# A change to a kernel

A Trainium2 kernel in raw Bass. Each change is traced through the code before it is run; then its result is given, and at the end why.

## The inputs

From the reference program:

~~~python
D_MODEL = 1024
BATCH = 1
SEQ = 256
DEPTH = 2
EPS = 1e-6
D_FF = 2816
CONV_WIDTH = 4
D_RG = D_MODEL // 2
RG_BLOCKS = 8
RG_C = 8.0
ML_HEADS = 4
D_ML = D_MODEL // 2
ML_HEAD_DIM = D_ML // ML_HEADS
ML_CHUNK = 128
D_AB_IN = 2 * D_RG + 4 * D_ML + 2 * ML_HEADS
NSA_HEADS = 16
NSA_GROUPS = 4
NSA_HEAD_DIM = 64
NSA_KV = NSA_GROUPS * NSA_HEAD_DIM
NSA_WIDTH = NSA_HEADS * NSA_HEAD_DIM
CMP_BLOCK = 32
CMP_STRIDE = 16
CMP_HIDDEN = 256
SEL_BLOCK = 64
SEL_TOPN = 8
WINDOW = 256
NSA_QBLOCK = 64
NSA_BRANCHES = 3
D_NSA_IN = NSA_WIDTH + 6 * NSA_KV + NSA_BRANCHES * NSA_HEADS
FORCED_SCORE = 1e6
N_EVEN = (DEPTH + 1) // 2
N_ODD = DEPTH // 2
DEPTH_2 = 1
CTX_LEN = 256
GRID_W = 64
POOL_WINDOWS = (2, 4, 8, 16)
POOL_WIDTH = D_MODEL // 2
POOL_GROUP = POOL_WIDTH // len(POOL_WINDOWS)
RET_HEADS = 4
RET_DK = 128
RET_DV = 256
RET_CHUNK = 128
ROPE_BASE = 10000.0
QK_WIDTH = RET_HEADS * RET_DK
V_WIDTH = RET_HEADS * RET_DV
OFF_POOL = 0
OFF_Q = OFF_POOL + POOL_WIDTH
def setup_inputs(seed=0):
    out = dict(first_inputs(seed))
    for name, value in second_inputs(seed + 1).items():
        if name != "x":
            out[name + "_2"] = value
    return out
def setup_inputs(seed=0):
    import zlib
    import numpy as np
    out = dict(_drawn_inputs(seed))
    spreads = {}
    factors = {'rg_b_r': 27.541,
     'rg_b_i': 8.0,
     'ml_conv_b': 5.144,
     'ml_b_i': 64.0,
     'nsa_pe_k': 8.0,
     'nsa_k_b1': 39.263,
     'nsa_v_b1': 7.943,
     'nsa_b_gate': 4.309,
     'norm_mix_g_2': 7.103,
     'norm_ffn_g_2': 36.376,
     'pool_scale_2': 3.134,
     'ret_norm_g_2': 24.036,
     'final_g_2': 7.757}
    for name, (base, spread) in spreads.items():
        noise = np.random.default_rng([zlib.crc32(name.encode()), seed]).standard_normal(out[name].shape)
        drawn = base * np.exp(spread * noise) if base else spread * noise
        out[name] = __import__('jax').numpy.asarray(drawn.astype(out[name].dtype))
    for name, factor in factors.items():
        out[name] = (out[name] * factor).astype(out[name].dtype)
    return out
~~~

## The kernel

This version passes the check below. Parts that the changes do not touch are left out, as marked.

~~~python
import concourse.bass as bass
from concourse import mybir
import numpy as np
from contextlib import ExitStack
F32 = mybir.dt.float32
F32R = mybir.dt.float32r
F16 = mybir.dt.float16
U32 = mybir.dt.uint32
ALU = mybir.AluOpType
ACT = mybir.ActivationFunctionType
AX = mybir.AxisListType
P = 128
T = 256
TT = T // P
D = 1024
# ... lines 16 to 20 left out
TILE = 2048
# ... lines 22 to 49 left out
WHOLE = {*(G_QUERY - i for i in range(1, 5)), *(G_NSA + n for n in (5, 6, 7, 8)),
# ... lines 51 to 53 left out
        self.sem, self.base = sem, 0
    def at(self, n):
        return self.sem, n + self.base
# ... lines 57 to 63 left out
class Arena:
    def __init__(self, nc, tag, start, end):
        self.nc, self.tag, self.at, self.end = nc, tag, start, end
    def __call__(self, name, cols, parts=P, dt=F32):
        size = (cols * (2 if dt == F16 else 4) + 31) // 32 * 32
        t = self.nc.alloc_sbuf_tensor_at(f"{self.tag}_{name}", [parts, cols], dt, offset=self.at)
        self.at += size
        assert self.at <= self.end, (self.tag, name, self.at, self.end)
        return t[:, :]
# ... lines 73 to 78 left out
class Modulation:
    def __init__(self, kernel):
        self.k = kernel
        self.at = kernel.ring_end + 80384
# ... lines 83 to 85 left out
        self.pick = work("pick", 2)
        work = Arena(kernel.nc, "modcols", kernel.ring_end + 28 * 1024, kernel.ring_end + 72 * 1024)
        self.places = [work(f"w{i}", D) for i in range(SLOTS)]
        self.rows, self.spill = work("rows", 2 * D), work("spill", D)
# ... lines 90 to 98 left out
    def place(self, n):
# ... lines 100 to 102 left out
    def load_rows(self, sp, part):
        rows = self.cond_rows(part)
        if COLUMNS[part][0]:
            sp.wait_ge(*self.summed.at(self.sums(COLUMNS[part][0])))
        sp.dma_start(rows, self.k.dram["cond_rows"][:, 0:rows.shape[1]].partition_broadcast(P).rearrange("p a d -> p (a d)")
                     ).then_inc(self.rows_here.sem, 16)
    def make_rows(self, act, part):
        at = list(COLUMNS).index(part) + 1
        act.wait_ge(*self.rows_here.at(16 * at))
        self.k.nc.scalar.activation(self.cond_rows(part), self.cond_rows(part), ACT.Silu).then_inc(self.rows_made.sem, 1)
    def load_column(self, sp, n):
# ... lines 114 to 117 left out
        sp.dma_start(self.place(n), self.k.dram["ada_cols"][n]).then_inc(self.here[n % SLOTS].sem, 16)
    def column(self, dve, n, part):
        rows = self.cond_rows(part)
        if n == COLUMNS[part][0]:
            dve.wait_ge(*self.rows_made.at(list(COLUMNS).index(part) + 1))
# ... lines 123 to 132 left out
        self.condw, self.pick = kept[:, 0:32 * KD].rearrange("p (k s) -> p k s", s=32), kept[:, 32 * KD:]
# ... lines 134 to 152 left out
class Context:
# ... lines 154 to 158 left out
        self.rows = work("in", TT * D).rearrange("p (t d) -> p t d", t=TT)
# ... lines 160 to 162 left out
        work.at = kernel.ring_end + 80 * 1024
# ... lines 164 to 181 left out
    def scalar_rows(self, act):
        s_ = self.k.nc.scalar
# ... lines 184 to 188 left out
        s_.activation(self.ss, self.ss, ACT.Sqrt, scale=1.0 / D, bias=self.k.eps).then_inc(self.var.sem, 1)
# ... lines 190 to 192 left out
        v_, k = self.k.nc.vector, self.k
# ... lines 194 to 198 left out
        for n, (part, s, g) in enumerate(((1, 0, 6), (1, 1, 6), (4, 0, 7))):
# ... lines 200 to 221 left out
    def vector_columns(self, dve):
        v_, g = self.k.nc.vector, self.k
# ... lines 224 to 228 left out
        def lows(b):
            dve.wait_ge(*self.high.at(2 * b + 2))
            for k in (2 * b, 2 * b + 1):
                v_.tensor_tensor(self.hcT[1][:, k, :], self.turned_part(k), self.hcT[0][:, k, :].bitcast(F32), ALU.subtract
                                 ).then_inc(self.low.sem, 1)
# ... lines 234 to 239 left out
class Kernel:
# ... lines 241 to 246 left out
        self.high = rings("high", SPLIT * TILE, dt=F32R)
        self.low = rings("low", SPLIT * TILE, dt=F32R)
# ... lines 249 to 264 left out
        self.banks = self.ctx.enter_context(nc.psum_tensor("bank", [P, 8 * 512], F32))
# ... lines 266 to 269 left out
        self.retired, self.blocks, self.update, self.closing = [], ExitStack(), None, None
# ... lines 271 to 314 left out
        at = (n - N_TILES + 4) % RAW * TILE
        return self.raw[:, at:at + TILE]
    def parts(self, n):
        at = (self.highs(n) - (N_TILES - len(WHOLE)) + 1) % SPLIT * TILE
# ... lines 319 to 324 left out
    def before(self, n):
        split = [i for i in range(self.first, n) if i not in WHOLE]
# ... lines 327 to 353 left out
        cut = slice(0, self.width(n))
        self.nc.scalar.activation(self.parts(n)[0][:, cut], self.raw_slot(n)[:, cut], ACT.Copy).then_inc(self.high_done.sem, 1)
    def make_lows(self, pool, used_end):
        end = min(used_end + SPLIT, self.first + self.tiles)
        def low(n, loop=0):
# ... lines 359 to 418 left out
        v_ = self.nc.vector
# ... lines 420 to 537 left out
        nc, ps = self.nc, self.psum
# ... lines 539 to 584 left out
    def ffn(self, g0, gain, part, beside=None, skip=0, early=None):
        nc, ps = self.nc, self.psum
        v_, s_ = nc.vector, nc.scalar
# ... lines 588 to 600 left out
        N = FFN_GROUPS
# ... lines 602 to 608 left out
        bank = lambda i, up: ps[2 * (i % 2) + up]
# ... lines 610 to 635 left out
        def _(pe):
            def gate_up(i, second, loop):
# ... lines 638 to 641 left out
                high, low = self.parts(n)
# ... lines 643 to 659 left out
            def down(i, loop, start, stop):
                n = tile_d(i)
                self.need(pe, n, 3 * loop)
                high, low = self.parts(n)
# ... lines 664 to 755 left out
        def _(dve):
            if first:
                link = Chain(dve, self.dve_chain)
                def weights(i, k):
                    high, low = self.parts(g0 + i)
# ... lines 761 to 767 left out
                for k in range(KD):
                    weights(k // 4, k % 4)
                    dve.wait_ge(*self.xhigh.at(k + 1))
                    v_.scalar_tensor_tensor(self.xT[1][:, k, :], self.x[:, k, :], gain[:, k:k + 1],
                                            self.xT[0][:, k, :].bitcast(F32), ALU.mult, ALU.subtract).then_inc(self.xlow.sem, 1)
# ... lines 773 to 789 left out
            def step(i, loop=0):
# ... lines 791 to 798 left out
                v_.tensor_tensor(h[1], pair(i, 1), h[0].bitcast(F32), ALU.subtract).then_inc(hlow.sem, 1)
# ... lines 800 to 826 left out
        self.update, self.closing = ("half", 4, None), tile_d(N - 1)
    def ring_tile(self, pe, g0, t, half=False):
        if half and g0 + t not in self.waited:
            self.need_half(pe, g0 + t)
        elif g0 + t not in self.waited:
# ... lines 832 to 906 left out
        s_, y = self.nc.scalar, self.lam_work[0]
# ... lines 908 to 912 left out
    def prepare_vector(self, dve):
        v_, link = self.nc.vector, Chain(dve, self.dve_chain)
# ... lines 915 to 919 left out
        v_.scalar_tensor_tensor(y, s1, -1.0, mx, ALU.mult, ALU.subtract).then_inc(self.lam1.sem, 1)
        dve.wait_ge(*self.wsplit.at(1))
        v_.tensor_tensor(self.wif_parts[1], self.wif, self.wif_parts[0].bitcast(F32), ALU.subtract).then_inc(self.wsplit.sem, 1)
    def prepare_vector_later(self, dve, group):
        v_, link = self.nc.vector, Chain(dve, self.dve_chain)
# ... lines 925 to 936 left out
    def ab(self):
        nc, ps, G = self.nc, self.psum, G_AB
        v_, s_ = nc.vector, nc.scalar
# ... lines 940 to 949 left out
        work.at = self.constants_end
# ... lines 951 to 966 left out
        def over(name, at, n, parts=P, dt=F32):
# ... lines 968 to 980 left out
        done, freed, tapped, conv, z, ifs, rows, silus, gelu = self.counters(
            "ab_done", "ab_freed", "ab_tapped", "ab_conv", "ab_padded", "ab_if", "ab_rows", "ab_silu", "ab_gelu")
# ... lines 983 to 991 left out
        bank = lambda n: ps[BANK[n]]
# ... lines 993 to 1004 left out
        def _(pool):
            g_ = nc.gpsimd
            pool.wait_ge(*mod.summed.at(mod.sums(COLUMNS["1A"][-1] + 1)))
            g_.memset(xa[:, :, 0:3], 0.0).then_inc(z.sem, 1)
            g_.memset(qk[:, :, 0:3], 0.0).then_inc(z.sem, 1)
            g_.memset(v1[:, :, :, 128:129], 1.0).then_inc(z.sem, 1)
            g_.memset(ones, 1.0).then_inc(z.sem, 1)
            self.make_lows(pool, G + AB_RG + 1 - SPLIT)
            pool.wait_ge(*xch.at(1))
            g_.tensor_tensor(xc_parts[1], xc, xc_parts[0].bitcast(F32), ALU.subtract).then_inc(xcl.sem, 1)
# ... lines 1015 to 1252 left out
        def _(dve):
# ... lines 1254 to 1288 left out
            v_.scalar_tensor_tensor(ex, mnP, 2.0, fr, ALU.mult, ALU.subtract).then_inc(r1.sem, 1)
# ... lines 1290 to 1300 left out
            v_.tensor_tensor(mn, cumP, ex, ALU.subtract).then_inc(r4.sem, 1)
# ... lines 1302 to 1350 left out
            v_.tensor_tensor(yA[1], r, yA[0].bitcast(F32), ALU.subtract).then_inc(ydone.sem, 1)
# ... lines 1352 to 1368 left out
        self.update, self.closing = ("one", 4, None), G + AB_OUT[3]
# ... lines 1370 to 1385 left out
    def nsa(self):
        nc, ps, G = self.nc, self.psum, G_NSA
        v_, s_ = nc.vector, nc.scalar
# ... lines 1389 to 1395 left out
        work.at = self.nsa_small_end
# ... lines 1397 to 1432 left out
        bank = lambda n: ps[BANK[n]]
        before = lambda n: max([m for m in range(n) if BANK[m] == BANK[n]], default=-1)
# ... lines 1435 to 1440 left out
        def _(pool):
            g_ = nc.gpsimd
            pool.wait_ge(*self.added.at(KD))
            self.clear_retired()
            g_.memset(causal[:, P:T], 0.0).then_inc(z.sem, 1)
            for i in range(2):
                g_.memset(XP[i][1][:, 64, :], 0.0).then_inc(z.sem, 1)
                g_.memset(hid[i].rearrange("p c g n -> p (c g n)"), 0.0).then_inc(z.sem, 1)
            g_.memset(kbd.rearrange("p a b n -> p (a b n)"), 0.0).then_inc(z.sem, 1)
# ... lines 1450 to 1705 left out
        def _(dve):
# ... lines 1707 to 1709 left out
            v_.tensor_tensor(gw_parts[1], gw, gw_parts[0].bitcast(F32), ALU.subtract).then_inc(gsplit.sem, 1)
# ... lines 1711 to 1755 left out
            v_.tensor_tensor(flat, flat, mx.unsqueeze(2).to_broadcast([P, 32, 16]), ALU.subtract).then_inc(mxs.sem, 1)
# ... lines 1757 to 1786 left out
            def o_low(j):
                dve.wait_ge(*ohigh.at(2 * j + 2))
                for k in (2 * j, 2 * j + 1):
                    v_.tensor_tensor(self.xT[1][:, k, :], ps[j][:, (k % 2) * T:(k % 2 + 1) * T],
                                     self.xT[0][:, k, :].bitcast(F32), ALU.subtract).then_inc(olow.sem, 1)
# ... lines 1792 to 1814 left out
        self.update, self.closing = ("one", 4, None), G + 17
# ... lines 1816 to 1820 left out
        v_ = self.nc.vector
# ... lines 1822 to 1830 left out
        v_ = self.nc.vector
# ... lines 1832 to 1843 left out
    def second(self):
        nc, ps, G = self.nc, self.psum, G_SECOND
        v_, s_ = nc.vector, nc.scalar
# ... lines 1847 to 1849 left out
        def at(name, kb, cols, dt=F32):
            return Arena(nc, f"mix2_{name}", self.ring_end + 1024 * kb - 64 * (kb >= 16), self.keep)(name, cols, dt=dt)
# ... lines 1852 to 1875 left out
        S = at("S", 72, 2048).rearrange("p (s h e) -> p s h e", s=2, h=4)
# ... lines 1877 to 1885 left out
        both, shaped, lgy, lge, lgr = self.counters("s2_root_both", "s2_shaped", "s2_lgy", "s2_lge", "s2_lg")
# ... lines 1887 to 1907 left out
        def _(pe):
            def unit(n):
                v, b, who = units[n]
                if n == 0:
                    pe.wait_ge(*c.low.at(4))
                if n >= 2:
                    pe.wait_ge(*freed.at(2 * n - 2))
                self.moving_cols(pe, [ps[(2 * n + t) % 4][:, :] for t in range(TT)], G, 2 * v, hcT if who == "c" else self.xT,
                                 done, n + 1 == NU or units[n + 1][0] != v, {0: c.low, FIRST_X: self.xlow}.get(n),
# ... lines 1917 to 2030 left out
        def _(act):
# ... lines 2032 to 2034 left out
            def evict(n):
                v, b, who = units[n]
                for t in range(TT):
# ... lines 2038 to 2041 left out
                    elif b == 1:
                        ins = s_.activation(qkn[:, t, 0:512], src, ACT.Copy)
                    elif b == 2:
# ... lines 2045 to 2065 left out
            s_.activation(R2, R2, ACT.Sqrt, scale=1.0 / D, bias=self.eps).then_inc(self.var.sem, 1)
# ... lines 2067 to 2167 left out
        def _(dve):
# ... lines 2169 to 2181 left out
            def low(k):
                dve.wait_ge(*self.xhigh.at(k + 1))
                v_.scalar_tensor_tensor(self.xT[1][:, k, :], sq[:, k, :], self.modT[:, k, 0:1], self.xT[0][:, k, :].bitcast(F32),
                                        ALU.add, ALU.subtract).then_inc(self.xlow.sem, 1)
            for k in range(KD):
                v_.scalar_tensor_tensor(sq[:, k, :], self.x[:, k, :], self.gA[:, 3, k:k + 1], R2, ALU.mult, ALU.mult
                                        ).then_inc(shaped.sem, 1)
                if k:
                    low(k - 1)
            low(KD - 1)
# ... lines 2192 to 2194 left out
            v_.scalar_tensor_tensor(y, s1, -1.0, mx, ALU.mult, ALU.subtract).then_inc(lgy.sem, 1)
# ... lines 2196 to 2207 left out
            for t in range(TT):
# ... lines 2209 to 2214 left out
                v_.tensor_tensor(lo, ra, rb, ALU.subtract)
# ... lines 2216 to 2255 left out
            for t in range(TT):
                for h in range(4):
                    n = 4 * t + h
                    last = v_.tensor_scalar(yv[:, t, h, :], yv[:, t, h, :], mv[:, n, 0:1], mv[:, n, 1:2], ALU.subtract, ALU.mult)
            last.then_inc(yn.sem, 1)
            for g in range(4):
                dve.wait_ge(*phigh.at(2 * (g // 2) + 2))
                v_.scalar_tensor_tensor(mT[1][:, g, :], ps[6 + g // 2][:, (g % 2) * T:(g % 2 + 1) * T], pscale[:, g:g + 1],
                                        mT[0][:, g, :].bitcast(F32), ALU.mult, ALU.subtract).then_inc(plow.sem, 1)
            dve.wait_ge(*gfree.at(8))
            def retained_low(b):
                dve.wait_ge(*rhigh.at(2 * b + 2))
                for k in (2 * b, 2 * b + 1):
                    v_.tensor_tensor(rT[1][:, k, :], ps[4 + b][:, (k % 2) * T:(k % 2 + 1) * T], rT[0][:, k, :].bitcast(F32),
                                     ALU.subtract).then_inc(rlow.sem, 1)
# ... lines 2271 to 2283 left out
            def merged_low(b):
                dve.wait_ge(*mhigh.at(b + 1))
                v_.tensor_tensor(two(mgT[1], b), ps[b][:, :], two(mgT[0], b).bitcast(F32), ALU.subtract).then_inc(mlow.sem, 2)
# ... lines 2287 to 2301 left out
        self.update, self.closing = ("gate", 4, self.modT[:, 16:24, 0]), G + OUT + 3
    def peer(self):
        nc, ps, G, mod = self.nc, self.psum, G_PEER, self.modulation
        v_, s_, g_ = nc.vector, nc.scalar, nc.gpsimd
        self.begin_stage()
        N = PEER_KEYS
        N0, EXP_AT, TURN_AT, GATE_AT = 39, 32, 36, 104
        DENSE, PICKED, CHUNK = 192, 64, 8
        QUADS = DENSE // 4
        PICKS = PEER_HEADS * PEER_TOPK // 2
        a_at = self.keep - N * T * 4 + 2048
        side = Arena(nc, "peerS", self.base, self.base + 4 * TILE * 4)
        high = side("high", 2 * D, dt=F32R).rearrange("p (s n) -> p s n", s=2)
# ... lines 2315 to 2321 stand in the diff
        SCALE, LOW_ACT = 2.0 ** 14, 3
        GA = side("GA", 3 * 2 * DENSE, dt=F32R).rearrange("p (b t) -> p b t", b=3)
        iota = side("iota", P)
        cell = lambda n: GA[:, n % 3, :]
        MAIN_HIGH, PACKED, MAIN_LOW = slice(0, P), slice(P, 2 * P), slice(2 * P, 3 * P)
        after = Arena(nc, "peerA", a_at, self.keep)
        A = after("A", N * DENSE).rearrange("p (n t) -> p n t", t=DENSE)
        rows = [after(f"row{i}", D) for i in range(4)]
        raw_more = [after(f"raw{i}", D) for i in range(2)]
        after.at = self.ring_end + 32 * 1024 + 46 * 1024 + 64
# ... lines 2332 to 2337 left out
        last_tile = Arena(nc, "peerL", a_at, self.keep)("last", 2 * D, dt=F32R).rearrange("p (s n) -> p s n", s=2)
        last_raw = Arena(nc, "peerLR", a_at + 8192, self.keep)("raw", 2 * D).rearrange("p (s n) -> p s n", s=2)
# ... lines 2340 to 2345 left out
        def raw_of(m):
            if m >= 2 * N - 2:
# ... lines 2348 to 2354 stand in the diff
        small = at("small", 12, 32)
        jot_, bias = small[:, 0:16], small[:, 16:24]
        xs = at("xs", 16, KD * T).rearrange("p (k t) -> p k t", k=KD)
        qT = at("qT", 16, 16 * T).rearrange("p (c t) -> p c t", c=16)
        rank = Arena(nc, "peerR", self.ring_end + 32 * 1024, self.ring_end + 32 * 1024 + 46 * 1024 + 64)
# ... lines 2360 to 2375 left out
        stored, here_iota, here_final, gate_made = self.counters("out_written", "pr_iota", "pr_final_g", "pr_gate_made")
# ... lines 2377 to 2384 left out
        made_high, made_low, used = self.counters("ex_high", "ex_low", "ex_used")
        low_right, low_left = self.counters("ex_low_right", "ex_low_left")
        SHARED, FIRST_PICK, LAST_PICK = N + 2, 8, 120
        pick_at = lambda i: FIRST_PICK + 7 * i // 4
        picks_at = lambda n: [i for i in range(PICKS) if pick_at(i) == n]
        rows_at = lambda n: [i for i in range(PICKS) if pick_at(i) - 5 == n]
        def places_at(n):
            first = {3: range(0, 4), 4: range(4, 8)}
# ... lines 2393 to 2399 stand in the diff
            if h:
                return low_right.at(m - SHARED + 1)
            mine = sum(left_on_dve(i) for i in range(SHARED, m + 1))
            return low_left.at(mine) if left_on_dve(m) else made_low.at(2 * SHARED + m - SHARED + 1 - mine)
# ... lines 2404 to 2408 left out
        gelued, upmult = self.counters("ex_gelu", "ex_up_weighted")
        wrows, wmm, wcopied, wmult = self.counters("w_rows", "w_product", "w_copied", "w_multiplied")
        whit, wlow, wpart = self.counters("w_hit", "w_low_rows", "w_low_part")
        gah, gal, gr, gc = self.counters("ex_ga_high", "ex_ga_low", "ex_gate_row", "ex_gate")
# ... lines 2413 to 2422 left out
        x_rows = self.x.rearrange("p k t -> p (k t)").rearrange("p (t d) -> p t d", t=TT)
        X_AT = 108
# ... lines 2425 to 2431 stand in the diff
        hits = [ps[4 + i][:, :].rearrange("p (j n) -> p j n", j=4) for i in range(2)]
        counts = ps[6][:, 0:P]
        jot_bank = ps[7][:, 0:16]
        gain_bank = ps[0][:, :]
        def weighted(n):
            return min(max(8 * ((n - N0) // 2), 0), DENSE)
        @self.block.sync
        def _(sp):
# ... lines 2440 to 2445 left out
            for m in range(2 * N):
                if m in (2 * N - 24, 2 * N - 18):
                    last = 2 * N - 2 if m == 2 * N - 24 else 2 * N - 1
                    sp.wait_ge(*gal.at(12))
                    sp.dma_start(raw_of(last), experts[last % N, :, D:]).then_inc(loaded[6 + last % 2].sem, 16)
# ... lines 2451 to 2456 left out
                if before >= 0 and not DEEP + 3 <= m < DEEP + 6:
                    if before >= SHARED:
                        sp.wait_ge(*low_made(before, 0))
                    sp.wait_ge(*low_made(before, 1))
                half = slice(0, D) if m < N else slice(D, 2 * D)
                sp.dma_start(raw_of(m), experts[m % N, :, half]).then_inc(loaded[raw_place(m)[0]].sem, 16)
# ... lines 2463 to 2469 left out
                if m == N + 16:
                    sp.wait_ge(*gc.at(2))
                    sp.dma_start(final, self.dram["final_g"].partition_broadcast(P).rearrange("p a d -> p (a d)")
                                 ).then_inc(here_final.sem, 16)
# ... lines 2474 to 2479 left out
        def _(pool):
            for m in range(2 * N):
                for h in range(2):
# ... lines 2483 to 2489 stand in the diff
                if m < N:
                    continue
# ... lines 2492 to 2495 left out
                for i in places_at(m - N):
                    if i >= 16 and i % 8 == 0:
                        pool.wait_ge(*shared.at(i // 8))
                    g_.indirect_dma_start(acts[:, i:i + 1], None, aside.rearrange("p n (t o) -> (p n t) o", o=1),
                                          bass.IndirectOffsetOnAxis(place_of[:, i:i + 1], 0)).then_inc(acts_here[i // 8 % 2].sem, 16)
                for i in rows_at(m - N):
                    if i >= 4:
                        pool.wait_ge(*row_used.at(i - 3))
                    g_.indirect_dma_start(rows[i % 4], None, experts.rearrange("n p (h d) -> (n p h) d", h=2),
                                          bass.IndirectOffsetOnAxis(row_of[:, i:i + 1], 0)).then_inc(row_here[i % 4].sem, 16)
            pool.wait_ge(*here_final.at(16))
            for i, t in enumerate(ORDER):
                pool.wait_ge(*tailed.at(2 * i + 1))
                g_.tensor_tensor(xt[:, t, 0, :], xt[:, t, 0, :], final[:, 0:512], ALU.mult).then_inc(finaled.sem, 1)
        @self.block.tensor
        def _(pe):
# ... lines 2512 to 2521 left out
            def up(n, halves=range(2)):
                if n >= 2:
                    pe.wait_ge(*gelued.at(n - 1))
                    if weighted(n - 2):
                        pe.wait_ge(*upmult.at(n - 3 - N0))
                for h in halves:
                    pe.wait_ge(*low_made(n, h))
                    for k in range(4 * h, 4 * h + 4):
                        last = self.product(ps[n % 2][:, 0:T], [u[:, n % 2, k * P:(k + 1) * P] for u in (high, low)],
                                            [x[:, k, :] for x in self.xT], k == 0, k == KD - 1)
                    last.then_inc(used.sem, 1)
# ... lines 2533 to 2544 left out
            def down(n):
                m = N + n
                pe.wait_ge(*gal.at(n + 1))
                for h in range(2):
                    pe.wait_ge(*low_made(m, h))
                    main(n, h, n == 0, False)
                    packed(n, h, n == 0, False).then_inc(used.sem, 1)
            def main(n, h, start, stop):
                return self.product(ps[4 + h][:, :], [cell(n)[:, part] for part in (MAIN_HIGH, MAIN_LOW)],
                                    [halves_of(N + n, i)[:, h * 512:(h + 1) * 512] for i in range(2)], start, stop)
            def packed(n, h, start, stop):
                for i in range(2):
                    last = nc.tensor.matmul(ps[6 + h][:, :], cell(n)[:, PACKED], halves_of(N + n, i)[:, h * 512:(h + 1) * 512],
# ... lines 2558 to 2594 left out
            for n in range(N):
# ... lines 2596 to 2608 left out
                if N0 <= n < N0 + QUADS:
                    if n == N0:
                        pe.wait_ge(*tk5.at(3))
                    if (n - N0) % 2:
                        quad(n - N0 - 1)
                        quad(n - N0)
# ... lines 2615 to 2619 left out
                if n == X_AT:
# ... lines 2621 to 2625 left out
                    pe.wait_ge(*gc.at(2))
# ... lines 2627 to 2630 left out
            for t in ORDER:
                for h in range(2):
                    for n in (N - 3, N - 2, N - 1):
                        if t == 1:
                            if h == 0:
                                pe.wait_ge(*gal.at(n + 1))
# ... lines 2637 to 2640 left out
        def _(act):
# ... lines 2642 to 2646 left out
                                  ACT.Copy).then_inc(sfree.sem, 1)
            def split(m, h):
# ... lines 2649 to 2656 stand in the diff
                m = 2 * N - 1
                act.wait_ge(*tile_here(m))
                for h in range(2):
                    cut = slice(h * 512, (h + 1) * 512)
                    s_.activation(halves_of(m, 0)[:, cut], raw_of(m)[:, cut], ACT.Copy).then_inc(last_high.sem, 1)
            def gelu(n):
                act.wait_ge(*used.at(2 * n + 2))
# ... lines 2664 to 2666 left out
                if w < DENSE:
                    s_.activation(A[:, n, w:], ps[n % 2][:, w:DENSE], ACT.Gelu)
# ... lines 2669 to 2671 left out
                s_.activation(apart[:, c % 2, n % CHUNK, :], ps[n % 2][:, DENSE:T], ACT.Gelu).then_inc(gelued.sem, 1)
            def copy_weights(q):
                act.wait_ge(*wmm.at(q + 1))
                n = N0 + 2 * (q // 2) + 2
                s_.activation(A[:, n:, 4 * q:4 * q + 4],
# ... lines 2677 to 2684 left out
            def split_weighted(n):
                if n >= N:
                    return
                if n >= 3:
# ... lines 2689 to 2695 stand in the diff
            self.root_act(act, 4)
            act.wait_ge(*self.released_at(G + 1))
# ... lines 2698 to 2704 left out
            for n in range(16):
# ... lines 2706 to 2714 left out
                if n == 13:
                    self.need(act, G_QUERY + 4)
                    for h in range(2):
                        split(0, h)
                if n == 14:
                    for h in range(2):
                        split(1, h)
            scores_out(3)
            split(2, 0)
            for n in range(N):
                gelu(n)
                split(n + 2, 1)
                if n == N0 - 1:
# ... lines 2728 to 2730 left out
                if N0 <= n < N0 + QUADS and (n - N0) % 2:
                    q = n - N0
# ... lines 2733 to 2740 left out
                if n == GATE_AT:
                    act.wait_ge(*gr.at(1))
                    for b in range(2):
                        s_.activation(g2[:, b * 512:(b + 1) * 512], ps[2 + b][:, :], ACT.Copy).then_inc(gc.sem, 1)
                if n == N - 3:
                    act.wait_ge(*wmult.at(QUADS))
# ... lines 2747 to 2757 stand in the diff
                    act.wait_ge(*row_used.at(PICKS))
                    s_.activation(rows[0][PICKED:, :], picked_sum[0:PICKED, :], ACT.Copy).then_inc(moved_up.sem, 1)
# ... lines 2760 to 2763 left out
            def square(i):
                t, cut = PIECES[i]
                act.wait_ge(*weighed.at(i + 1))
                s_.activation(spill[:, cut], x_rows[:, t, cut], ACT.Square, scale=1.0 / 32,
# ... lines 2768 to 2788 left out
        def _(dve):
# ... lines 2790 to 2834 left out
            def weigh_up(n):
# ... lines 2836 to 2838 left out
                v_.tensor_tensor(A[:, n, 0:w], ps[n % 2][:, 0:w], A[:, n, 0:w], ALU.mult).then_inc(upmult.sem, 1)
            def weigh_stored(q):
                n = N0 + 2 * (q // 2) + 2
                dve.wait_ge(*wcopied.at(q + 1))
                dve.wait_ge(*gelued.at(n))
                a = A[:, 0:n, 4 * q:4 * q + 4]
# ... lines 2845 to 2849 left out
            def x_low(k):
                dve.wait_ge(*xhigh.at(k + 1))
                v_.scalar_tensor_tensor(self.xT[1][:, k, :], xs[:, k, :], self.modT[:, 24 + k, 0:1],
                                        self.xT[0][:, k, :].bitcast(F32), ALU.add, ALU.subtract).then_inc(xlow.sem, 1)
# ... lines 2854 to 2866 left out
            for b in range(4):
# ... lines 2868 to 2874 left out
                if b == 3:
                    for t in range(TT):
                        sums = best.rearrange("p (b t h) k -> p t b h k", b=4, t=TT)[:, t]
                        v_.tensor_tensor(weight[:, 8 * t:8 * t + 8].rearrange("p (b h) k -> p b h k", b=4), sums,
                                         sums[:, :, :, 0:1].to_broadcast([P, 4, 2, 16]), ALU.subtract).then_inc(tk1.sem, 1)
# ... lines 2880 to 2888 left out
                for part, (which, out) in enumerate(((hi, i1), (lo, i2))):
                    link(v_.tensor_tensor(eq, which[:, r].unsqueeze(3).to_broadcast([P, 4, 16, 16]), jot_there if b else jot,
                                          ALU.is_equal))
                    link(v_.tensor_tensor(eq, eq, ids[:, r, part, :].unsqueeze(2).to_broadcast([P, 4, 16, 16]), ALU.mult))
# ... lines 2893 to 2905 left out
            v_.tensor_tensor(GL, GT, GH, ALU.subtract).then_inc(wpart.sem, 1)
# ... lines 2907 to 2909 left out
            for q in range(4):
                unit_rows(q)
# ... lines 2912 to 2918 stand in the diff
                    weigh_up(n)
                if n == N - 3:
                    split_low(0)
                    split_low(1)
                q = n - N0
# ... lines 2924 to 2926 left out
                elif q and q + 3 < QUADS:
# ... lines 2928 to 2932 left out
                        for h in range(2):
                            v_.tensor_copy(xt[:, t, h, :], ps[4 + 2 * t + h][:, :]).then_inc(xcopied.sem, 1)
# ... lines 2935 to 2941 stand in the diff
                dve.wait_ge(*acts_here[j % 2].at(128 * (j // 2 + 1)))
                v_.tensor_tensor(share[:, cut], share[:, cut], acts[:, cut], ALU.mult).then_inc(shared.sem, 1)
                dve.wait_ge(*shared.at(j + 2))
            def pick(i):
                if i % 8 == 0:
                    share_acts(i // 8)
                dve.wait_ge(*row_here[i % 4].at(16 * (i // 4 + 1)))
                if i == 0:
                    ins = v_.tensor_scalar(picked_sum, rows[0], share[:, 0:1], None, ALU.mult)
                else:
                    dve.wait_ge(*row_used.at(i))
                    ins = v_.scalar_tensor_tensor(picked_sum, rows[i % 4], share[:, i:i + 1], picked_sum, ALU.mult, ALU.add)
# ... lines 2954 to 2965 stand in the diff
                    v_.tensor_tensor(both_halves, both_halves, rows[0][PICKED:, :], ALU.add).then_inc(folded.sem, 1)
                if n == LAST_PICK + 4:
                    dve.wait_ge(*folded.at(1))
                    v_.tensor_tensor(both_halves, both_halves, g2[PICKED:, :], ALU.mult).then_inc(folded.sem, 1)
                if n == LAST_PICK + 5:
                    dve.wait_ge(*folded.at(2))
                    v_.tensor_tensor(x_rows[PICKED:, 1, :], both_halves, x_rows[PICKED:, 1, :], ALU.add).then_inc(folded.sem, 1)
                if n == N - 10:
                    for h in range(2):
                        m, cut = 2 * N - 1, slice(h * 512, (h + 1) * 512)
# ... lines 2976 to 2985 stand in the diff
                dve.wait_ge(*banked.at(2 * ORDER.index(t) + h + 1))
                if t:
                    dve.wait_ge(*moved_up.at(h + 2))
                    link(v_.tensor_tensor(o, o, rows[1][tokens, h * 512:(h + 1) * 512], ALU.add))
                link(v_.tensor_tensor(o, o, g2[tokens, h * 512:(h + 1) * 512], ALU.mult))
                for piece, cut in PIECES:
                    if piece == t and cut.start // 512 == h:
                        w = x_rows[tokens, t, cut]
# ... lines 2994 to 3003 left out
            def low_half(i):
                t = ORDER[i]
                dve.wait_ge(*root2.at(i + 1))
                v_.reciprocal(rstd[:, i:i + 1], rstd[:, i:i + 1]).then_inc(inverted.sem, 1)
# ... lines 3008 to 3013 stand in the diff
            summed_up(0, 0)
# ... lines 3015 to 3019 left out
def build(nc, dram, out, first=0, tiles=N_TILES):
# ... lines 3021 to 3023 left out
    with k.ctx:
        k.start()
        k.ffn(G_FFN1A, 0, "1A")
        k.ab()
        k.end_stage()
        k.ffn(G_FFN2A, 2, "2A")
# ... lines 3030 to 3042 left out
def rows_tiles(w):
    r = w.shape[0] // 256
    return [w[256 * i:256 * (i + 1)].reshape(2, P, D).transpose(1, 0, 2).reshape(P, TILE) for i in range(r)]
# ... lines 3046 to 3053 left out
        both = np.concatenate([w_gu[:, 256 * i:256 * (i + 1)], w_gu[:, D_FF + 256 * i:D_FF + 256 * (i + 1)]], 1)
# ... lines 3055 to 3072 left out
def layout(x, ffn1_norm, ffn1_w_gu, ffn1_w_down, mix_norm, ffn2_norm, ffn2_w_gu, ffn2_w_down, ab_w_in,
# ... lines 3074 to 3082 left out
    for i, part in enumerate((0, 1, 4, 5, 6, 7, 2, 3)):
        ab_tiles[AB_IN[i]] = cols_block(ab, 256 * part, 256)
# ... lines 3085 to 3093 left out
    part = lambda i: nsa[:, 1024 + 256 * i:1024 + 256 * (i + 1)]
# ... lines 3095 to 3097 left out
    n_tiles = [cols_block(part(kv), 0, 256) for kv in (0, 1)]
    n_tiles += q_tiles[:3] + [w1_tiles[kv][half] for half in range(2) for kv in range(2)] + q_tiles[3:]
    n_tiles += [cols_block(part(2), 0, 256), cols_block(part(4), 0, 256)]
    n_tiles += tiles_of(cols_block(np.concatenate([part(3), part(5)], 1), 0, 512))
# ... lines 3102 to 3119 left out
    v = peer_v_2[0].reshape(P, P, D)
    experts = np.concatenate([u.transpose(1, 3, 2, 0).reshape(P, P, D), v.transpose(1, 0, 2)], 2)
# ... lines 3122 to 3152 left out
    rows = T // 64
# ... lines 3154 to 3170 left out
    return dict(
# ... lines 3172 to 3176 left out
        ada_cols=ada_w_2[0][:, :5 * D].T.reshape(40, P, D), cond_rows=np.concatenate([c_2[0], c_ctx_2])[None],
# ... lines 3178 to 3181 left out
OUT_SHAPE = (1, T, D)
# ... lines 3183 to 3196 left out
~~~

## The check

Each version is built for the chip and then run in the instruction-level simulator with its race detector on. The run must end, and the outputs must be finite and agree with the reference within bounds. A version can fail by a data race, a semaphore race, a deadlock, NaN or inf, wrong values, a read of memory that it has not written, or a refusal by the build. The simulator fills memory that was never written with NaN and refuses most reads of bytes that still belong to an earlier tile.

## Change 1, to the kernel above

~~~diff
--- before.py
+++ after.py
@@ -2315,7 +2315,10 @@
         low = side("low", 2 * D, dt=F32R).rearrange("p (s n) -> p s n", s=2)
         g2 = Arena(nc, "peerG2", side.at, a_at)("g2", D)
         units_at = side.at
-        O1, O2 = side("O1", 16 * P), side("O2", 16 * P)
+        O1 = side("O1", 16 * P)
+        third = Arena(nc, "peerS3", side.at, a_at)
+        third = [third(n, D, dt=F32R) for n in ("high", "low")]
+        side.at += 16 * P * 4
         side = Arena(nc, "peerS2", side.at, a_at)
         xraw = side("raw", 3 * D).rearrange("p (s n) -> p s n", s=3)
         GT, I1T, I2T = (side(n, T) for n in ("GT", "I1T", "I2T"))
@@ -2348,7 +2351,12 @@
                 return last_raw[:, m % 2, :]
             s = raw_place(m)[0]
             return xraw[:, s, :] if s < 3 else raw_more[s - 3]
-        halves_of = lambda m, part: last_tile[:, part, :] if m == 2 * N - 1 else (high, low)[part][:, m % 2, :]
+        def halves_of(m, part):
+            if m == 2 * N - 1:
+                return last_tile[:, part, :]
+            place = m % 2 if m < N else (m - N) % 3
+            return third[part] if place == 2 else (high, low)[part][:, place, :]
+        raw_cell = lambda n: ps[n % 2 + (2 if n < 2 else 0)][:, 0:DENSE]
         at = lambda name, kb, cols: Arena(nc, f"peerT_{name}", self.ring_end + 1024 * kb - 64 * (kb >= 16), self.keep)(name, cols)
         keys = at("keys", 0, TILE)
         mod.rows = [at(f"row{i}", 8 + 2 * i, 512) for i in range(2)]
@@ -2393,7 +2401,7 @@
             return first.get(n, [i for i in range(8, PICKS) if pick_at(i - 8) - 1 == n])
         def left_on_dve(m):
             n = m - N
-            return m >= SHARED and (n < FIRST_PICK or n < LAST_PICK and (n - FIRST_PICK) % 7 in (4, 6))
+            return m >= SHARED and (n < FIRST_PICK or n < LAST_PICK and (n - FIRST_PICK) % 7 in (2, 4, 6))
         def low_made(m, h):
             if m < SHARED:
                 return made_low.at(2 * m + h + 1)
@@ -2425,7 +2433,7 @@
         squares, rstd = self.stat[:, 16:21], self.stat[:, 21:23]
         PIECES = [(1, slice(0, 512)), (1, slice(512, 1024)), (0, slice(0, 512)), (0, slice(512, 768)), (0, slice(768, 1024))]
         ORDER = (1, 0)
-        final, spill = O1[:, D:2 * D], O2[:, 0:1024]
+        final, spill = O1[:, D:2 * D], rows[2]
         units = Arena(nc, "peerU", units_at, units_at + 4 * TILE * 2)
         uhigh, ulow, ucol = (units(n, 16 * P, dt=F16).rearrange("p (q n) -> p q n", q=16) for n in ("high", "low", "col"))
         GL, GH = units("GL", T), units("GH", T, dt=F16)
@@ -2483,7 +2491,7 @@
                     if m < 2 * N - 1 and not (m >= SHARED and (h or left_on_dve(m))):
                         cut = slice(h * 512, (h + 1) * 512)
                         pool.wait_ge(*made_high.at(2 * m + h + 1))
-                        g_.tensor_tensor(low[:, m % 2, cut], raw_of(m)[:, cut], high[:, m % 2, cut].bitcast(F32),
+                        g_.tensor_tensor(halves_of(m, 1)[:, cut], raw_of(m)[:, cut], halves_of(m, 0)[:, cut].bitcast(F32),
                                          ALU.subtract).then_inc(made_low.sem, 1)
                 if m == 8:
                     g_.iota(token[:, 0:1].bitcast(U32), [[1, 1]], base=0, channel_multiplier=1).then_inc(counted.sem, 1)
@@ -2649,8 +2657,8 @@
                 if m >= 2 * N - 1:
                     return
                 act.wait_ge(*tile_here(m))
-                if m >= 2:
-                    act.wait_ge(*used.at(2 * (m - 2) + h + 1))
+                if m >= 2 and m != N + 2:
+                    act.wait_ge(*used.at(2 * (m - (2 if m < N + 2 else 3)) + h + 1))
                 cut = slice(h * 512, (h + 1) * 512)
                 s_.activation(halves_of(m, 0)[:, cut], raw_of(m)[:, cut], ACT.Copy).then_inc(made_high.sem, 1)
             def split_last():
@@ -2689,7 +2697,12 @@
                     act.wait_ge(*used.at(2 * N + 2 * (n - 3) + 2))
                 if weighted(n):
                     act.wait_ge(*upmult.at(n - N0 - 1))
-                s_.activation(cell(n)[:, 0:DENSE], A[:, n, :], ACT.Copy).then_inc(gah.sem, 1)
+                s_.activation(cell(n)[:, 0:DENSE], A[:, n, :], ACT.Copy)
+                if n in (2, 3):
+                    act.wait_ge(*upmult.at(N - N0 - 2))
+                elif n >= 4:
+                    act.wait_ge(*gal.at(n - 1))
+                s_.activation(raw_cell(n), A[:, n, :], ACT.Copy).then_inc(gah.sem, 1)
             for i in range(4):
                 act.wait_ge(*self.added.at(2 * i + 2))
                 s_.activation(xs[:, 2 * i:2 * i + 2, :], self.x[:, 2 * i:2 * i + 2, :], ACT.Square).then_inc(self.squared.sem, 1)
@@ -2747,11 +2760,13 @@
                     split_weighted(0)
                     split_weighted(1)
                 split(n + 3, 0)
+            split(N + 2, 1)
+            split(N + 3, 0)
             for n in range(N):
                 if n < N - 3:
                     split_weighted(n + 2)
-                split(N + n + 2, 1)
-                split(N + n + 3, 0)
+                split(N + n + 3, 1)
+                split(N + n + 4, 0)
                 if n == N - 4:
                     split_weighted(N - 1)
                 if n == LAST_PICK + 1:
@@ -2912,7 +2927,7 @@
             def split_low(n):
                 dve.wait_ge(*gah.at(n + 1))
                 for place, tokens in ((slice(DENSE, 2 * P), slice(P, DENSE)), (MAIN_LOW, MAIN_HIGH)):
-                    last = v_.tensor_tensor(cell(n)[:, place], A[:, n, tokens], cell(n)[:, tokens].bitcast(F32), ALU.subtract)
+                    last = v_.tensor_tensor(cell(n)[:, place], raw_cell(n)[:, tokens], cell(n)[:, tokens].bitcast(F32), ALU.subtract)
                 last.then_inc(gal.sem, 1)
             for n in range(N0, N):
                 if weighted(n):
@@ -2935,7 +2950,7 @@
             def low_half_of(m, h):
                 cut = slice(h * 512, (h + 1) * 512)
                 dve.wait_ge(*made_high.at(2 * m + h + 1))
-                v_.tensor_tensor(low[:, m % 2, cut], raw_of(m)[:, cut], high[:, m % 2, cut].bitcast(F32), ALU.subtract
+                v_.tensor_tensor(halves_of(m, 1)[:, cut], raw_of(m)[:, cut], halves_of(m, 0)[:, cut].bitcast(F32), ALU.subtract
                                  ).then_inc((low_left, low_right)[h].sem, 1)
             def share_acts(j):
                 cut = slice(8 * j, 8 * j + 8)
@@ -2954,12 +2969,12 @@
                 ins.then_inc(row_used.sem, 1)
             for n in range(2, N):
                 split_low(n)
+                for i in picks_at(n):
+                    pick(i)
                 if n < N - 1:
                     if left_on_dve(N + n):
                         low_half_of(N + n, 0)
                     low_half_of(N + n, 1)
-                for i in picks_at(n):
-                    pick(i)
                 both_halves = picked_sum[PICKED:, :]
                 if n == LAST_PICK + 3:
                     dve.wait_ge(*moved_up.at(1))
@@ -2976,10 +2991,6 @@
                         dve.wait_ge(*last_high.at(h + 1))
                         v_.tensor_tensor(halves_of(m, 1)[:, cut], raw_of(m)[:, cut], halves_of(m, 0)[:, cut].bitcast(F32),
                                          ALU.subtract).then_inc(last_low.sem, 1)
-                if n == N // 2:
-                    dve.wait_ge(*gc.at(2))
-                    dve.wait_ge(*here_final.at(16))
-                    link(v_.tensor_copy(gain_bank, final[:, 512:]))
             def summed_up(t, h):
                 tokens = slice(0, PICKED if t else P)
                 o = ps[4 + 2 * t + h][tokens, :]
@@ -3008,6 +3019,9 @@
                 dve.wait_ge(*inverted.at(i + 1))
                 v_.scalar_tensor_tensor(xt[:, t, 1, :], xt[:, t, 1, :], rstd[:, i:i + 1], gain_bank, ALU.mult, ALU.mult
                                         ).then_inc(ended_dve.sem, 1)
+            dve.wait_ge(*gal.at(N))
+            dve.wait_ge(*here_final.at(16))
+            link(v_.tensor_copy(gain_bank, final[:, 512:]))
             dve.wait_ge(*folded.at(3))
             summed_up(1, 0)
             summed_up(1, 1)
~~~

### Trace

1. The hunks in order.
   - `O2` goes; its 8192 bytes become `third` (high and low, 4096 each).
   - `halves_of` uses 2 places for m < N and 3 from N on. `raw_cell` names ps[2], ps[3] for n = 0, 1 and ps[n%2] after.
   - `left_on_dve` gains residue 2.
   - `spill` moves to `rows[2]`.
   - Pool and DVE lows write through `halves_of`.
   - The `used` wait in `split` changes distance.
   - `split_weighted` also copies A to PSUM, with new waits.
   - Act's splits run one tile further ahead, and `split_low` reads `raw_cell`.
   - Picks precede low halves.
   - The `gain_bank` copy moves to the tail, and its `gc` wait goes.

2. Space. `third` takes 2 * 1024 * 4 = 8192 bytes and `side.at += 16 * P * 4` adds 8192, so later offsets do not move. The list comprehension calls the Arena before rebinding the name. Tag `peerS3` differs from the other printed tags.

3. Does `third` overlap live data? `units` starts at `units_at`: uhigh 0-4096, ulow to 8192, ucol to 12288, GL to 13312, GH to 13824. `third` is 8192-16384, so ucol, GL and GH lie under it. Its first write is `split(N + 2, 0)`, at the end of Act's first loop, n=127. At n=125 Act ran `act.wait_ge(*wmult.at(QUADS))`. That follows `wcopied`, which follows `wmm` of all 48 quads. PE's reads are over, and so are the row writes they waited for. `g2` (0-4096) and `final` (4096-8192) stay inside O1.

4. Place reuse, N=128. Tiles N and N+1 take places 0 and 1, last held by N-2 and N-1; the wait is on m-2. N+2 is new and skips it. N+3 takes place 0 after N, with `used.at(2 * (m - 3) + h + 1)`. A middle tile N+60 has place 0, predecessor N+57. Tile 2N-2 has 126%3=0, predecessor 2N-5, consumed by down(123), before the special last three. Tiles 2N-3, 2N-2 and 2N-1 sit in place 2, place 0 and `last_tile`, all distinct. A low is written after `made_high`, hence after the same `used` value.

5. Is each split made exactly once? The first loop ends with (N+1,1), (N+2,0). Then come (N+2,1), (N+3,0); iteration 0 makes (N+3,1), (N+4,0). The order of `made_high` increments stays 2m+h+1. The last is (2N-2,1) at n=123; larger m returns.

6. Low counters. Of the left halves below tile 2N-1, Pool skips exactly those that `left_on_dve` names, and DVE makes them in rising n. `low_left.at(mine)` and `made_low.at(... - mine)` use the same function, so the counts follow residue 2.

7. PSUM writes. `raw_cell(0)` and `raw_cell(1)` go to ps[2], ps[3] at Act n=125, after Act itself copied the gate out of them at n=104. The PE lines around X_AT are left out; the printed DVE copies there read ps[4] to ps[7]. For n=2, ps[0] was last used by up(126). `weighted` is nonzero from n=41, whose `upmult` value is 1; n=127 gives 87. `upmult.at(N - N0 - 2)` is 128-39-2 = 87, so PE and DVE have left both ps[0] and ps[1]. The Gelu reads are Act's own, and the same wait covers them: `weigh_up(127)` itself waits `gelued.at(128)`.

8. For n=4 onward, `gal.at(n - 1)` means split_low(n-2) has finished, the former reader of that bank. DVE may then be reading n-1, in the other bank. So Act writes and DVE reads never share a bank, which the Trainium skill (PSUM) would count as a collision. Operands: Act writes fp32 to PSUM; DVE subtracts with one PSUM input and one SBUF input. `tokens` 128:192 gives 64 columns for 192:256, and 0:128 fills 256:384.

9. The first copy, into `cell(n)`, no longer signals. Is it covered by `gah` on the second? The Trainium skill (TensorE) calls Act a strict FIFO, and `gelu` already leaves its A copy to a following activation's `gelued`. The increment sits on an engine instruction, so completion of the second covers the first.

10. Can Act and DVE wait on each other? At Act iteration j, split_weighted(j+2) needs split_low(j). That needs gah(j+1), already given, and DVE's iteration j-1, whose highs are split. Then split(N+j+4,0) needs used of tile N+j+1, so gal(j+2) and that tile's left low half, which is DVE's at iteration j+1 where `left_on_dve` holds and Pool's otherwise. Act has already made split_weighted(j+1) and high N+j+1. At j=1 this is down(2), with split_weighted(2) made at j=0. Before the loop, split(N+3,0) needs down(0), whose lows are Pool's and whose gal(1) came from DVE n=125. At j=124, split_weighted(127) needs split_low(125), fed by gah(126) from j=123.

11. Picks before low halves: pick at n needs rows gathered at Pool index n-5, and acts gathered at latest n-3 (pick_at(8j-1)-1 = 5+14j against 8+14j). Pool there needs highs already made, and `row_used` from the pick seven indices before the gathered one. DVE's new order adds no cycle. Loads: even with three raw slots, tile N+j+4 needs the low of N+j+1, which DVE can make. The call of `split_last` is not printed. Its surrounding Act splits needed used of N+j+1 before the change too, and the new gal wait is weaker.

12. `gain_bank` is ps[0]. The copy now waits `gal.at(N)`, after Act's last ps[0] write (n=126) and DVE's read. `here_final.at(16)` covers `final`. The lost `gc.at(2)`: is `g2` still ordered for DVE at n=124? Every `gah` increment comes from Act after the gate copies at n=104, and split_low waits `gah`. That closes it. The last of A's rows under `last_raw` (8192/768 to 16384/768, rows 10 to 21) are read long before the load at m=2N-24, through `low_made(before, 1)`.

13. `spill` on `rows[2]`: Act waited `row_used.at(PICKS)` before the tail, so gathers and picks of that row buffer are over. Printed later uses touch only rows[0] and rows[1].

14. Weighing: no fault was found. The riskiest new access is the write of `raw_cell(n)` into ps[0] and ps[1], closed by `upmult.at(N - N0 - 2)` and `gal.at(n - 1)`. What remains is the unprinted PE use of ps[2] and ps[3] near X_AT and any leftover use of `O2`. The forecast is a pass.

Verdict before the run: it passes the check (chance of passing: 86 in 100).

### Result

The version passed the check. It also gave the right result on a Trainium2 chip.

## Why change 1 passed

A near version failed with a data race:

~~~text
PsumBankConflict: PSUM bank conflict (core 0): DVE READ(bank) and the earlier Activation WRITE(bank) both use PSUM bank 3, partitions 0-31, and nothing orders them: the earlier instruction is Activation instruction #1490 and engine DVE is only synchronized with Activation instructions through #1488.
Prior Instruction I-20968 : ACT Activation out=[dt.float32@bank_set+1728:[[4096, 128], [1, 192]]] in=[dt.float32@peerA_A_11236_set+192:[[24576, 128], [1, 192]], 0, 1, 0] func=ActivationFunctionType.Copy  update:S[ex_ga_high]++1
[cut]
~~~

From that version to this one:

~~~diff
--- before.py
+++ after.py
@@ -2357,5 +2357,5 @@
             place = m % 2 if m < N else (m - N) % 3
             return third[part] if place == 2 else (high, low)[part][:, place, :]
-        raw_cell = lambda n: (ps[3] if n < 2 else ps[1])[:, n % 2 * DENSE:(n % 2 + 1) * DENSE]
+        raw_cell = lambda n: ps[n % 2 + (2 if n < 2 else 0)][:, 0:DENSE]
         at = lambda name, kb, cols: Arena(nc, f"peerT_{name}", self.ring_end + 1024 * kb - 64 * (kb >= 16), self.keep)(name, cols)
         keys = at("keys", 0, TILE)
@@ -2992,8 +2992,4 @@
                         v_.tensor_tensor(halves_of(m, 1)[:, cut], raw_of(m)[:, cut], halves_of(m, 0)[:, cut].bitcast(F32),
                                          ALU.subtract).then_inc(last_low.sem, 1)
-                if n == N // 2:
-                    dve.wait_ge(*gc.at(2))
-                    dve.wait_ge(*here_final.at(16))
-                    link(v_.tensor_copy(gain_bank, final[:, 512:]))
             def summed_up(t, h):
                 tokens = slice(0, PICKED if t else P)
@@ -3024,4 +3020,7 @@
                 v_.scalar_tensor_tensor(xt[:, t, 1, :], xt[:, t, 1, :], rstd[:, i:i + 1], gain_bank, ALU.mult, ALU.mult
                                         ).then_inc(ended_dve.sem, 1)
+            dve.wait_ge(*gal.at(N))
+            dve.wait_ge(*here_final.at(16))
+            link(v_.tensor_copy(gain_bank, final[:, 512:]))
             dve.wait_ge(*folded.at(3))
             summed_up(1, 0)
~~~

The easiest place to break was the new PSUM copy of A. Act writes `raw_cell(n)` while DVE may still be in `split_low(n - 1)`, because `gah` releases DVE cell by cell.

Here `ps[n % 2 + (2 if n < 2 else 0)]` puts cells 0 and 1 in banks 2 and 3, and alternates later cells between banks 0 and 1. `upmult.at(N - N0 - 2)`, value 87, holds cells 2 and 3 until the last `weigh_up`. From n = 4, `gal.at(n - 1)` means that `split_low(n - 2)`, the bank's previous reader, has ended.

The near version kept two cells in column halves of one bank. The message's write at +1728 is 3 * 512 + 192, so it is `raw_cell(1)` in bank 3, carrying `ex_ga_high`. The DVE read is not printed, but the message's numbers place it. Act #1490 is the copy into `raw_cell(1)`, #1489 the copy into `cell(1)`, and #1488 the copy into `raw_cell(0)` that raises `gah` to 1. A DVE synchronized only through #1488 has waited for `gah.at(1)` and not `gah.at(2)`, so the read is that of `split_low(0)`. Disjoint columns do not help: the message orders whole banks, and the Trainium skill (PSUM) says a different address in the same bank and quadrant still collides.

Using bank 0 for even cells also forced `gain_bank`, which is `ps[0]`, to be filled after `gal.at(N)` instead of at `n == N // 2`. Both the simulator and the chip run passed.

The trace in hindsight. The forecast was right. Steps 7 and 8 decided it: cells 0 and 1 have their own banks, 87 is the last `upmult` value, and `gal.at(n - 1)` frees the bank of cell n - 2. Step 12 closed the moved `gain_bank` copy.

Step 8 argues mainly from n = 4; the pair that failed in the near version, the write of cell 1 against the read of cell 0, is closed by the bank split in step 7, and was not taken by itself.

Step 7 left the PE lines near `X_AT` open, step 11 the call of `split_last`, and step 14 any leftover use of `O2`. Step 12 leans on `before`, whose definition is left out. The pass shows no failure from these.

To carry over. When a scratch copy moves into PSUM between a producing and a consuming engine, check by whole bank which cell each may touch at once: column halves of one bank do not separate them. Then check every other tenant of the banks taken, such as a constant parked there early.
